# A change to a kernel

A Trainium2 kernel in raw Bass. Each change is traced through the code before it is run; then its result is given, and at the end why.

## The inputs

From the reference program:

~~~python
D_MODEL = 1024
BATCH = 1
SEQ = 128
DEPTH = 2
DEC_BATCH = 1
DEC_SEQ = 1024
PAST_LEN = 128
GRID_W = 64
N_MIXERS = 2
EXPAND = 2
D_INNER = EXPAND * D_MODEL
N_HEADS = 8
HEAD_DIM = D_INNER // (2 * N_HEADS)
V_DIM = 2 * HEAD_DIM
AXIS_DIM = HEAD_DIM // 2
ROPE_BASE = 10000.0
N_FOURIER_GROUPS = 8
FOURIER_GROUP_DIM = D_INNER // N_FOURIER_GROUPS
N_FOURIER_LAYERS = (DEPTH + 1) // 2
N_ATTN_LAYERS = DEPTH // 2
Q_BLOCK = 128
EPS = 1e-6
LAMBDA_STD = 0.1
kernel_name = 'hybrid_fnet_diffattn_dit_step'
_drawn_inputs = setup_inputs
def setup_inputs(seed: int = 0) -> dict:
    key = jax.random.key(seed)
    ks = jax.random.split(key, 19)
    nrm = jax.random.normal
    f32 = jnp.float32
    return {
        'x_prompt': nrm(ks[0], (BATCH, SEQ, D_MODEL), f32),
        'x_sample': nrm(ks[1], (DEC_BATCH, DEC_SEQ, D_MODEL), f32),
        'cache_k': nrm(ks[2], (DEC_BATCH, N_ATTN_LAYERS, PAST_LEN, N_HEADS, 2 * HEAD_DIM), f32),
        'cache_v': nrm(ks[3], (DEC_BATCH, N_ATTN_LAYERS, PAST_LEN, N_HEADS, V_DIM), f32),
        'c': nrm(ks[4], (DEC_BATCH, D_MODEL), f32),
        'c_ctx': nrm(ks[5], (D_MODEL,), f32),
        'norm_g': 1.0 + 0.01 * nrm(ks[6], (DEPTH, D_MODEL), f32),
        'w_ada': 0.5 * D_MODEL ** -0.5 * nrm(ks[7], (DEPTH, D_MODEL, 3 * D_MODEL), f32),
        'b_ada': 0.01 * nrm(ks[8], (DEPTH, 3 * D_MODEL), f32),
        'w_in_fourier': D_MODEL ** -0.5 * nrm(ks[9], (N_FOURIER_LAYERS, D_MODEL, 2 * D_INNER), f32),
        'w_out_fourier': D_INNER ** -0.5 * nrm(ks[10], (N_FOURIER_LAYERS, D_INNER, D_MODEL), f32),
        'w_in_attn': D_MODEL ** -0.5 * nrm(ks[11], (N_ATTN_LAYERS, D_MODEL, 4 * D_INNER), f32),
        'w_out_attn': D_INNER ** -0.5 * nrm(ks[12], (N_ATTN_LAYERS, D_INNER, D_MODEL), f32),
        'lam_q1': LAMBDA_STD * nrm(ks[13], (N_ATTN_LAYERS, HEAD_DIM), f32),
        'lam_k1': LAMBDA_STD * nrm(ks[14], (N_ATTN_LAYERS, HEAD_DIM), f32),
        'lam_q2': LAMBDA_STD * nrm(ks[15], (N_ATTN_LAYERS, HEAD_DIM), f32),
        'lam_k2': LAMBDA_STD * nrm(ks[16], (N_ATTN_LAYERS, HEAD_DIM), f32),
        'subln_g': 1.0 + 0.01 * nrm(ks[17], (N_ATTN_LAYERS, V_DIM), f32),
        'final_norm_g': 1.0 + 0.01 * nrm(ks[18], (D_MODEL,), f32),
    }
def setup_inputs(seed=0):
    import zlib
    import numpy as np
    out = dict(_drawn_inputs(seed))
    spreads = {}
    factors = {'cache_k': 7.531,
     'cache_v': 6.55,
     'norm_g': 5.907,
     'b_ada': 4.032,
     'lam_q1': 64.0,
     'lam_k1': 64.0,
     'lam_q2': 7.231,
     'lam_k2': 7.907,
     'subln_g': 63.831,
     'final_norm_g': 32.638}
    for name, (base, spread) in spreads.items():
        noise = np.random.default_rng([zlib.crc32(name.encode()), seed]).standard_normal(out[name].shape)
        drawn = base * np.exp(spread * noise) if base else spread * noise
        out[name] = __import__('jax').numpy.asarray(drawn.astype(out[name].dtype))
    for name, factor in factors.items():
        out[name] = (out[name] * factor).astype(out[name].dtype)
    return out
~~~

## The kernel

This version passes the check below. Parts that the changes do not touch are left out, as marked.

~~~python
import math
from contextlib import ExitStack
import numpy as np
import concourse.bass as bass
from concourse import mybir
F32 = mybir.dt.float32
F32R = mybir.dt.float32r
ALU = mybir.AluOpType
ACT = mybir.ActivationFunctionType
AX = mybir.AxisListType
P = 128
D = 1024
DT = D // P
NS = 1024
NP = 128
T = NS + NP
CH = 384
NCH = T // CH
TT = T // P
# ... lines 20 to 22 left out
UC = 256
PAST = 128
KEYS = NS + PAST
QT = NS // P
QUAD = 4 * P
HIGH = 168448
SLOTS = 578
# ... lines 30 to 33 left out
LAM_INIT = 0.8 - 0.6 * math.exp(-0.3 * 1)
SCALE = float(P) ** -0.5
BANK = 512
def split3(ap):
    return ap.rearrange("p (a b) -> p a b", a=NCH)
# ... lines 39 to 50 left out
class InverseRms:
    def __init__(self, sh, sem, ps, name, first, stop, sum_bank, banks):
        self.sh, self.ps, self.first, self.stop, self.sum_bank, self.banks = sh, ps, first, stop, sum_bank, banks
        self.summed, self.rooted, self.inverted, self.spread, self.done = (
            sem(f"{name}_rms_{n}") for n in ("summed", "rooted", "inverted", "spread", "done"))
    def factor(self):
        return self.sh.rms[:, self.first:self.stop]
    def sums(self, pe):
# ... lines 59 to 69 left out
    def root(self, act):
        act.wait_ge(self.summed, 1)
        act.activation(self.factor(), self.ps[:, self.sum_bank, self.first:self.stop], ACT.Sqrt, bias=self.sh.eps[:, 0:1],
                       scale=1.0 / D).then_inc(self.rooted, 1)
# ... lines 74 to 85 left out
        self.q, self.k, at = [], [], sh.base
# ... lines 87 to 110 left out
class ProjectTiles:
    def __init__(self, nc, sh, w_src):
        def tile(name, shape, offset, dt=F32R):
            return nc.alloc_sbuf_tensor_at(f"p1_{name}", shape, dt, offset=sh.base + offset)
        self.w_src = w_src
# ... lines 116 to 119 left out
        at = {(0, 1): (73728, 79872), (0, 0): (86016, 104448), (1, 0): (92160, 110592), (1, 1): (98304, 116736)}
        self.quarter = {key: tuple(tile(f"h{key[0]}{key[1]}_{part}", [P, DT // 2, CH], offset)
                                   for part, offset in zip(("hi", "lo"), offsets)) for key, offsets in at.items()}
        self.w_raw = tile("w_raw", [P, 2, DT * UC], 122880, F32)
        self.w = [[tile(f"w{s}_{part}", [P, DT, UC], offset + 8192 * k) for k, part in enumerate(("hi", "lo"))]
                  for s, offset in enumerate((139264, 49152))]
        self.x_in = [nc.alloc_semaphore(f"p1_x_in{c}") for c in range(NCH)]
        self.t_done, self.h_hi_done, self.h_lo_done = (nc.alloc_semaphore(f"p1_{n}") for n in ("t_done", "h_hi_done", "h_lo_done"))
        self.t_summed = nc.alloc_semaphore("p1_t_summed")
        self.raw_in = [nc.alloc_semaphore(f"p1_raw_in{s}") for s in range(2)]
# ... lines 130 to 138 left out
    def load_x(self, eng, x_src, c):
        tok = slice(c * CH, (c + 1) * CH)
# ... lines 141 to 146 left out
    def split_hi(self, act, n, b, s=0, rows=slice(0, DT)):
        cols = slice(b * P, (b + 1) * P)
        act.wait_ge(self.raw_in[n % 2], 16 * (n // 2) + 16)
        act.copy(self.w[s][0][:, rows, cols], self.raw(n)[:, rows, cols]).then_inc(self.w_hi_done, 1)
    def split_lo(self, dve, n, b, count, s=0, rows=slice(0, DT)):
        cols = slice(b * P, (b + 1) * P)
        dve.wait_ge(self.w_hi_done, count)
        dve.tensor_tensor(self.w[s][1][:, rows, cols], self.raw(n)[:, rows, cols],
                          self.w[s][0][:, rows, cols].bitcast(F32), ALU.subtract).then_inc(self.w_lo_done, 1)
class OutTiles:
    NR = 4
    AHEAD_D, LATE_D = (slice(0, 5), slice(7, 8)), slice(5, 7)
    def __init__(self, nc, sh, layer):
# ... lines 160 to 162 left out
        self.w_raw = tile("w_raw", [P, 2, D], 186368)
# ... lines 164 to 166 left out
        self.sq = tile("sq", [P, CH], 203776)
        self.y_in = [nc.alloc_semaphore(f"o{layer}_y_in{s}") for s in range(self.NR)]
        self.w_in = [nc.alloc_semaphore(f"o{layer}_w_in{s}") for s in range(2)]
        self.x_out = [nc.alloc_semaphore(f"o{layer}_x_out{d}") for d in range(DT)]
    def begin(self, nc, sh, layer):
        w_at, y_at = ((49152, 0), (0, 131072))[layer]
        def at(name, shape, offset):
            return nc.alloc_sbuf_tensor_at(f"o{layer}_{name}", shape, F32R, offset=sh.base + offset)
        self.w = at("w", [P, DT, 2, ET, P], w_at)
        self.y_hi, self.y_lo = at("y_hi", [P, ET, CH], y_at), at("y_lo", [P, ET, CH], y_at + 24576)
        self.w_hi_done, self.w_lo_done, self.y_hi_done, self.y_lo_done = (
            nc.alloc_semaphore(f"o{layer}_{n}") for n in ("w_hi_done", "w_lo_done", "y_hi_done", "y_lo_done"))
        if layer == 1:
            self.ahead_hi, self.ahead_lo = (nc.alloc_semaphore(f"o{layer}_{n}") for n in ("ahead_hi", "ahead_lo"))
    def raw(self, e, ds):
        return self.w_raw[:, e % 2, :].rearrange("p (d c) -> p d c", c=P)[:, ds, :]
    def w_hi(self, act, e, ds=slice(0, DT)):
        act.wait_ge(self.w_in[e % 2], 16 * (e // 2 + 1))
        act.copy(self.w[:, ds, 0, e, :], self.raw(e, ds)).then_inc(self.w_hi_done, 1)
    def w_lo(self, dve, e, ds=slice(0, DT)):
        dve.wait_ge(self.w_hi_done, e + 1)
        dve.tensor_tensor(self.w[:, ds, 1, e, :], self.raw(e, ds), self.w[:, ds, 0, e, :].bitcast(F32),
                          ALU.subtract).then_inc(self.w_lo_done, 1)
    def ahead_w_hi(self, act, e):
        act.wait_ge(self.w_in[e % 2], 16)
        for ds in self.AHEAD_D:
            act.copy(self.w[:, ds, 0, e, :], self.raw(e, ds)).then_inc(self.ahead_hi, 1)
    def ahead_w_lo(self, dve, e):
        for k, ds in enumerate(self.AHEAD_D):
            dve.wait_ge(self.ahead_hi, 2 * e + k + 1)
            dve.tensor_tensor(self.w[:, ds, 1, e, :], self.raw(e, ds), self.w[:, ds, 0, e, :].bitcast(F32),
                              ALU.subtract).then_inc(self.ahead_lo, 1)
    def first_y_hi(self, act, e):
        act.wait_ge(self.y_in[e % self.NR], 16)
        act.copy(self.y_hi[:, e, :], self.y_raw[:, e % self.NR, :]).then_inc(self.y_hi_done, 1)
    def first_y_lo(self, dve, e):
        dve.wait_ge(self.y_hi_done, e + 1)
        dve.tensor_tensor(self.y_lo[:, e, :], self.y_raw[:, e % self.NR, :], self.y_hi[:, e, :].bitcast(F32),
                          ALU.subtract).then_inc(self.y_lo_done, 1)
    def load_y(self, eng, y_src, k, c, e):
        eng.dma_start(self.y_raw[:, k % self.NR, :], y_src[e][:, c * CH:(c + 1) * CH]).then_inc(self.y_in[k % self.NR], 16)
    def load_w(self, eng, w_src, e):
        eng.dma_start(self.w_raw[:, e % 2, :], w_src[e]).then_inc(self.w_in[e % 2], 16)
    def load(self, eng, y_src, w_src):
        for e in range(self.NR):
            self.load_y(eng, y_src, e, 0, e)
            if e < 2:
                self.load_w(eng, w_src, e)
XW = 1156
class FoldTiles:
    def __init__(self, nc, sh):
        self.x = nc.alloc_sbuf_tensor_at("f_x", [P, DT, XW], F32, offset=sh.base + 152384)
        self.w_raw = nc.alloc_sbuf_tensor_at("f_w_raw", [P, 3, 2, QUAD], F32, offset=sh.base + 36992)
        self.stored = [nc.alloc_semaphore(f"p0_stored{s}") for s in range(2)]
        self.raw_in = [nc.alloc_semaphore(f"f_raw_in{s}") for s in range(3)]
    def rows(self, k):
        d, odd = k % DT, k // DT
        return self.x[:, d, SLOTS * odd:SLOTS * (odd + 1)]
    def load_w(self, eng, w_u, j, q, d):
        eng.dma_start(self.w_raw[:, j % 3].rearrange("p a b -> p (a b)"), w_u[q, d]).then_inc(self.raw_in[j % 3], 16)
def modulated_gate(nc, sh, fold, x_in, cond, w_ada, b_ada, norm_g, lam_in, subln, final_g, ident, w_src, g_d, w_u):
    with ExitStack() as ctx:
        def at(name, shape, offset, dt=F32):
            return nc.alloc_sbuf_tensor_at(f"g_{name}", shape, dt, offset=sh.base + offset)
# ... lines 231 to 241 stand in the diff
        stage = at("stage", [P, 2, T], 139392)
        sums = at("sums", [P, 8 * DT], 148608)
        cnd = at("cond", [P, DT, 2], 148864)
        lam4, lam2, elam = at("lam4", [P, 4], 148928), at("lam2", [P, 2], 148960), at("elam", [P, 2], 148992)
# ... lines 246 to 261 stand in the diff
        ones_set = sem("ones_set")
        subln_done, lam_prod, lam_mm, lam_exp, lam_done = (sem(n) for n in ("subln_done", "lam_prod", "lam_mm", "lam_exp", "lam_done"))
        sq_done = sem("sq_done")
        ss_step = sem("ss_step")
        rms_summed, rms_rooted, rms_inverted, rms_spread, rms_done = (
            sem(f"rms_{n}") for n in ("summed", "rooted", "inverted", "spread", "done"))
        t_done = sem("t_done")
        h_hi_done = sem("h_hi_done")
        h_lo_done = sem("h_lo_done")
        shifted = sem("shifted")
        fold_step = sem("fold_step")
        raw_in = [sem(f"raw_in{s}") for s in range(2)]
        hi_ready = [sem(f"hi_ready{s}") for s in range(2)]
        lo_ready = [sem(f"lo_ready{s}") for s in range(2)]
        proj_done = sem("proj_done")
        drained = [sem(f"drained{s}") for s in range(2)]
        stored = fold.stored
        wada_in = [sem(f"wada_in{s}") for s in range(2)]
        weighed_done = sem("weighed_done")
        sum_turned = sem("sum_turned")
# ... lines 282 to 289 stand in the diff
        PER = DT
        GROUPS = len(SUM_UNITS) * PER
        def sum_bank(group):
            return 3 + 4 * (group % 2)
        def wada_total(r):
            return 16 * (r // 2 + 1) if r < DT else 8 * DT + 32 * ((r - DT) // 2 + 1)
        block = ctx.enter_context(nc.Block())
        def banks(b):
            return ps[:, 4 * b:4 * b + NCH, 0:CH]
        @block.sync
# ... lines 300 to 314 stand in the diff
                    sp.dma_start(wada[:, s, :], w_ada[1, row][:, 0:2 * D]).then_inc(wada_in[s], 16)
                else:
                    sp.dma_start(wada[:, s, 0:D], w_ada[1, row][:, 2 * D:3 * D]).then_inc(wada_in[s], 16)
                    sp.dma_start(wada[:, s, D:2 * D], w_ada[0, row][:, 2 * D:3 * D]).then_inc(wada_in[s], 16)
            sp.wait_ge(mod_mm, 1)
            for r in range(2):
                load_wada(r)
            for n in range(H):
                if n + 2 < H:
                    sp.wait_ge(lo_ready[n % 2], n // 2 + 1)
                    sp.dma_start(w_raw[:, n % 2, :], w_src[n + 2]).then_inc(raw_in[n % 2], 16)
                for r in HALF_ROWS[n]:
                    if r + 2 < 2 * DT:
                        sp.wait_ge(weighed_done, r + 1)
                        load_wada(r + 2)
                if n == H - 1:
                    sp.wait_ge(weighed_done, 2 * DT)
                    for j in range(3):
                        fold.load_w(sp, w_u, j, 0, j)
                for b in range(2):
                    sp.wait_ge(drained[b], n + 1)
                    sp.dma_start(g_d[2 * n + b], stage[:, b, :]).then_inc(stored[b], 16)
        @block.tensor
        def _(pe):
            pe.wait_ge(ones_set, 2)
            pe.wait_ge(silu_done, 1)
            for k in range(DT):
                pe.wait_ge(wada0_in[k], 16)
                for q in range(NQ):
                    mm = pe.matmul(ps[0:2, q, :], sh.cond[:, k, :], wada0[:, k, q * BANK:(q + 1) * BANK],
                                   start=(k == 0), stop=(k == DT - 1))
                if k == DT - 1:
                    mm.then_inc(mod_mm, 1)
# ... lines 348 to 370 stand in the diff
                if group >= 2:
                    pe.wait_ge(summed, group - 1)
                for m in range(4):
                    j, c = (4 * group + m) // 2 % (2 * DT), m % 2
# ... lines 375 to 401 stand in the diff
                                mm = product(n, b, d, j, c, a, xv)
                        if d == DT - 1:
                            mm.then_inc(proj_done, 1)
                        if n in SUM_UNITS and b == 0:
                            turn_sums(PER * SUM_UNITS.index(n) + d)
        @block.scalar
# ... lines 408 to 414 stand in the diff
                act.activation(sq[:, k % 2, :], x[:, k, 0:T], ACT.Square).then_inc(sq_done, 1)
            act.wait_ge(lam_mm, 1)
            act.activation(elam[:, :], ps[:, LAM, 0:2], ACT.Exp).then_inc(lam_exp, 1)
            def split_hi(n):
                act.wait_ge(raw_in[n % 2], 16 * (n // 2) + 16)
                if n >= 2:
# ... lines 421 to 476 stand in the diff
            dve.wait_ge(mod_biased, 1)
# ... lines 478 to 507 stand in the diff
                if row == 0:
                    if r > 0:
                        dve.wait_ge(sum_turned, PER)
                    for c in range(2):
                        op = dve.tensor_scalar(weighed[:, c, :], wada[:, s, :], sh.cond[:, row, c:c + 1], None, ALU.mult)
                else:
                    dve.wait_ge(weighed_done, r)
                    for c in range(2):
                        op = dve.scalar_tensor_tensor(weighed[:, c, :], wada[:, s, :], sh.cond[:, row, c:c + 1],
                                                      weighed[:, c, :], ALU.mult, ALU.add)
                op.then_inc(weighed_done, 1)
            def add_up(group):
                dve.wait_ge(sum_turned, group + 1)
                dve.tensor_reduce(sums[:, 4 * group:4 * group + 4], ps[:, sum_bank(group), :].rearrange("p (a b) -> p a b", b=P),
                                  AX.X, ALU.add).then_inc(summed, 1)
            steps = [0]
            def step(op):
                steps[0] += 1
                op.then_inc(fold_step, 1)
            def settle():
                dve.wait_ge(fold_step, steps[0])
            def fold_tile(d):
                dve.wait_ge(shifted, d + 1)
                settle()
                h = x[:, d, :]
                signs = ((ALU.add, ALU.subtract), (ALU.subtract, ALU.add))
                for odd, (sign, other) in enumerate(signs):
                    one, late = first[:, odd, :], rest[:, odd, :]
# ... lines 536 to 538 left out
                step(dve.tensor_copy(first[:, 0, 0:257:256], h[:, 0:768:767]))
                step(dve.tensor_copy(rest[:, 0, 1:66:64], h[:, 1024:1152:127]))
                settle()
                step(dve.tensor_copy(first[:, 1, 256:257], first[:, 1, 128:129]))
                step(dve.tensor_copy(rest[:, 0, 0:1], first[:, 0, 128:129]))
                settle()
                for odd, (sign, other) in enumerate(signs):
                    two = fold.rows(DT * odd + d)
                    up = first[:, odd, :].rearrange("p (a b) -> p a b", b=257)[:, :, 0:P]
                    down = first[:, odd, 1:513].rearrange("p (a b) -> p a b", b=256)[:, :, 255:127:-1]
                    step(dve.tensor_tensor(two[:, 0:256].rearrange("p (a b) -> p a b", b=P), up, down, sign))
                    step(dve.tensor_tensor(two[:, 256:512].rearrange("p (a b) -> p a b", b=P), up, down, other))
                    step(dve.tensor_copy(two[:, 512:578], rest[:, odd, :]))
            for n in range(1, H):
                if n + 1 < H:
                    split_lo(n + 1)
# ... lines 555 to 567 stand in the diff
            dve.tensor_tensor(sh.mod[:, 0, 2 * DT:3 * DT], by_tile[:, 3 * DT:4 * DT],
                              sh.bias[:, 0, 2 * DT:3 * DT], ALU.add).then_inc(modulated, 1)
            dve.wait_ge(biased, 1)
            scale = sh.mod[:, 1, DT:2 * DT]
            dve.scalar_tensor_tensor(scale, scale, 1.0, sh.norm_g[:, 1], ALU.add, ALU.mult).then_inc(modulated, 1)
        @block.gpsimd
        def _(pool):
            pool.memset(sh.ones[:, :], 1.0).then_inc(ones_set, 1)
            pool.memset(sh.eps[:, :], EPS).then_inc(ones_set, 1)
def project(nc, sh, tiles, x_src, x_stored, rope, out, kept_d, past, ahead, heads):
    LAYER = 1
    ROPE, GATE = 2 * H, H
    UNITS = ROPE + GATE
    EVENTS = ("first", "sixth", "near_near", "seventh", "fifth", "far_near", "near_far", "late0", "late1")
    SUMS = ("second", "third", "far_far", "far_near", "near_far")
    def made(n, event):
        return 1 + int(event == "late1") if n == 0 else 2 + len(EVENTS) * (n - 1) + EVENTS.index(event) + 1
    def value_made(j, at):
        return made(UNITS - 1, "late1") + TT * j + at + 1
    def moved(n, event):
        return 4 if n == 0 else 4 + 3 * (n - 1) + ("near_near", "late0", "late1").index(event) + 1
    def summed(n, event):
        return len(SUMS) * (n - 1) + SUMS.index(event) + 1
# ... lines 591 to 596 left out
    with ExitStack() as ctx:
        def at(name, shape, offset, dt=F32):
            return nc.alloc_sbuf_tensor_at(f"p1_{name}", shape, dt, offset=sh.base + offset)
        def sem(name):
            return sh.own(nc.alloc_semaphore(f"p1_{name}"))
# ... lines 602 to 604 left out
        made_x = [at(f"made{s}", [P, 2, T], 49152 + 9216 * s) for s in range(2)]
        turned = at("turned", [P, 2, T], 67584)
# ... lines 607 to 627 left out
        ps = ctx.enter_context(nc.psum_tensor("p1_ps", [P, 8, BANK], F32))
# ... lines 629 to 634 left out
        PIECES = [(slice(0, NS - 2 * CH), 0), (slice(NS - 2 * CH, CH), 1)]
        STEPS = [(c, d) for c in range(NCH) for d in range(DT)]
        x_in = [sh.own(semaphore) for semaphore in tiles.x_in]
        t_done, h_hi_done, h_lo_done = (sh.own(semaphore) for semaphore in (tiles.t_done, tiles.h_hi_done, tiles.h_lo_done))
# ... lines 639 to 641 left out
        raw_in = [sh.own(semaphore) for semaphore in tiles.raw_in]
# ... lines 643 to 648 left out
        proj_done = sem("proj_done")
# ... lines 650 to 656 left out
        lit, scaled = sem("lit"), sem("scaled")
        past_in, past_hi_done, past_lo_done, past_out = (sem(f"past_{n}") for n in ("in", "hi_done", "lo_done", "out"))
        drained = [sem(f"drained{s}") for s in range(2)]
# ... lines 660 to 676 left out
        def _(sp):
# ... lines 678 to 683 left out
            def store_turned(n):
                name = "qk"[n // H]
                for b in range(2):
                    sp.wait_ge(cut_hi_done, 2 * n + b + 1)
                    for c in range(2):
                        rows = slice(64 * c, 64 * c + 64)
# ... lines 690 to 692 left out
                for b in range(2):
                    sp.wait_ge(cut_lo_done, 2 * n + b + 1)
                    for c in range(2):
                        rows = slice(64 * c, 64 * c + 64)
# ... lines 697 to 785 left out
        def _(pe):
# ... lines 787 to 794 left out
            def product(bank, left, right, first, stop):
                for i, ((w_hi, w_lo), (x_hi, x_lo)) in enumerate(zip(left, right)):
                    for j, (a, x) in enumerate(passes(w_hi, w_lo, x_hi, x_lo)):
                        mm = pe.matmul(ps[:, bank, 0:CH], a, x, start=(first and i == 0 and j == 0),
                                       stop=(stop and i == len(left) - 1 and j == 2), skip_group_check=True)
                return mm
# ... lines 801 to 843 left out
            def values(j):
                p, i = j % 2, j // 2
                w_hi, w_lo = tiles.w[p]
# ... lines 847 to 854 left out
                for at, t in enumerate(ORDER):
# ... lines 856 to 859 left out
                    tok = slice(t % 3 * P, t % 3 * P + P)
# ... lines 861 to 869 left out
            def own_attention(n, at, drained_ahead):
                s = n % 2
                if at == 0:
# ... lines 873 to 875 left out
                    for half in range(2):
                        for j, (a, x) in enumerate(passes(*(part[:, s, half, :] for part in own_qk[0]),
                                                          *(part[:, s, half, :] for part in own_qk[1]))):
                            mm = pe.matmul(ps[:, SCORE, half * P:(half + 1) * P], a, x, start=(j == 0), stop=(j == 2),
                                           skip_group_check=True)
# ... lines 881 to 904 left out
        def _(act):
            def mixed_hi(m):
# ... lines 907 to 911 left out
                for i in range(4):
                    bias = d_shift[:, i:i + 1] if m == 2 else sh.mod[:, LAYER, 4 + i, 0:1]
# ... lines 914 to 939 left out
            for d in range(DT):
                act.wait_ge(t_done, 2 * DT + d + 1)
                for tok, which in PIECES:
                    op = act.activation(tiles.late_hi[:, d, tok], tiles.x_late[:, d, tok], ACT.Identity,
                                        bias=sh.mod[:, LAYER, d, which:which + 1])
# ... lines 945 to 1053 left out
            def norm(d):
                if d == 0:
                    dve.wait_ge(inverse_rms.done, 1)
                    dve.wait_ge(x_in[NCH - 1], 16)
                for tok, which in PIECES:
                    x = tiles.x_late[:, d, tok]
                    op = dve.scalar_tensor_tensor(x, x, sh.mod[:, LAYER, DT + d, which:which + 1],
                                                  sh.ss[:, 2 * CH + tok.start:2 * CH + tok.stop], ALU.mult, ALU.mult)
                op.then_inc(t_done, 1)
            def low_half(d):
                dve.wait_ge(h_hi_done, 2 * DT + d + 1)
                for tok, which in PIECES:
                    op = dve.scalar_tensor_tensor(tiles.late_lo[:, d, tok], tiles.x_late[:, d, tok],
                                                  sh.mod[:, LAYER, d, which:which + 1],
                                                  tiles.late_hi[:, d, tok].bitcast(F32), ALU.add, ALU.subtract)
                op.then_inc(h_lo_done, 1)
# ... lines 1070 to 1125 left out
            def scale(n):
                for b in range(2):
                    dve.wait_ge(evicted, moved(n, f"late{b}"))
                    dve.wait_ge(lit, 2 * (n - ROPE) + b + 1)
                    x = made_x[n % 2][:, b, :]
                    dve.tensor_scalar(x, x, out["scale"][:, b:b + 1], None, ALU.mult).then_inc(scaled, 1)
# ... lines 1132 to 1229 left out
def fourier_mix(nc, sh, fold, w_u, w_ny, g_d, y_d, dft_tok, dft_chan, ahead):
    with ExitStack() as ctx:
        free = [nc.sbuf_base]
        def at(name, shape, dt, offset):
            return nc.alloc_sbuf_tensor_at(f"f_{name}", shape, dt, offset=offset)
# ... lines 1235 to 1240 left out
        def sem(name):
            return sh.own(nc.alloc_semaphore(f"f_{name}"))
# ... lines 1243 to 1247 left out
        w_raw = fold.w_raw
        w_sum, _ = own("w_sum", [P, 2, QUAD])
        w_hi, _ = own("w_hi", [P, 3, QUAD], F32R)
        w_lo, _ = own("w_lo", [P, 3, QUAD], F32R)
# ... lines 1252 to 1285 left out
        ps = ctx.enter_context(nc.psum_tensor("f_ps", [P, 8, BANK], F32))
        raw_in = [sh.own(semaphore) for semaphore in fold.raw_in]
# ... lines 1288 to 1315 left out
        sh.heads_stored = [(semaphore, 16 * H // 2) for semaphore in y_out]
# ... lines 1317 to 1328 left out
        cols = {}
# ... lines 1330 to 1341 left out
        PIECES = [("A", 0), ("A", 1), ("B", 0), ("B", 1)]
# ... lines 1343 to 1676 left out
def out_project(nc, sh, layer, y_src, w_src, x_src, x_dst, tiles, stored, y_out=None, following=None):
    with ExitStack() as ctx:
        def at(name, shape, offset, dt=F32):
            return nc.alloc_sbuf_tensor_at(f"o{layer}_{name}", shape, dt, offset=sh.base + offset)
        def sem(name):
            return sh.own(nc.alloc_semaphore(f"o{layer}_{name}"))
# ... lines 1683 to 1691 left out
        w_raw, y_raw, x, sq, NR = tiles.w_raw, tiles.y_raw, tiles.x, tiles.sq, tiles.NR
        ps = ctx.enter_context(nc.psum_tensor(f"o{layer}_ps", [P, 8, BANK], F32))
# ... lines 1694 to 1704 left out
        x_in = [sem(f"x_in{d}") for d in range(DT)]
# ... lines 1706 to 1840 left out
            def square(c, d):
                act.wait_ge(x_done, DT * c + d + 1)
                if c + d > 0:
                    act.wait_ge(ss_done, DT * c + d)
                act.activation(sq[:, :], x[d], ACT.Square).then_inc(sq_done, 1)
# ... lines 1846 to 1980 left out
def attention(nc, sh, keys_in, g_d, y_d, ahead, following):
    with ExitStack() as ctx:
        def sb(name, shape, dt=F32):
            return ctx.enter_context(nc.sbuf_tensor(f"a_{name}", shape, dt))
        def sem(name):
            return sh.own(nc.alloc_semaphore(f"a_{name}"))
        q, k, v = keys_in.q, keys_in.k, keys_in.v
        def at(name, shape, offset, dt=F32):
            return nc.alloc_sbuf_tensor_at(f"a_{name}", shape, dt, offset=sh.base + offset)
# ... lines 1990 to 1997 left out
        ps = ctx.enter_context(nc.psum_tensor("a_ps", [P, 8, BANK], F32))
# ... lines 1999 to 2023 left out
        STEPS = 2 * QT
# ... lines 2025 to 2206 left out
                def low_half(at_step, n):
                    if at_step is None:
                        return
                    i, m = at_step
                    tiles = GROUPS[n]
                    dve.wait_ge(at_hi_done, NG * (STEPS * i + m) + n + 1)
                    into = at_lo[:, tiles[0]:tiles[-1] + 1, :].rearrange("p a b -> p (a b)")
                    hi = at_hi[:, tiles[0]:tiles[-1] + 1, :].rearrange("p a b -> p (a b)").bitcast(F32)
                    dve.tensor_tensor(into, ps[:, TURN, 0:len(tiles) * P], hi, ALU.subtract).then_inc(at_lo_done, 1)
# ... lines 2216 to 2294 left out
        sh = Shared()
        sh.semaphores, sh.cleared = [], []
        def sb(name, shape):
            return ctx.enter_context(nc.sbuf_tensor(name, shape, F32))
        sh.ones = sb("ones", [P, P])
        sh.cond = sb("cond_silu", [P, DT, 2])
        sh.bias = sb("ada_bias", [P, 2, 3 * DT, 2])
        sh.norm_g = sb("norm_g_cols", [P, 2, DT, 2])
        sh.ident = sb("ident", [P, P])
        sh.rms = sb("rms", [P, TT])
        sh.eps = sb("eps", [P, 1])
        sh.mod = sb("mod", [P, 2, 3 * DT, 2])
        sh.ss = sb("ss", [P, T])
        sh.neg_lam = sb("neg_lam", [P, 1])
        sh.subln = sb("subln_col", [P, 2])
        sh.final_g = sb("final_g_col", [P, DT])
        sh.base = (nc.sbuf_base + 31) // 32 * 32
# ... lines 2312 to 2345 left out
    half = np.arange(NS // 4)
# ... lines 2347 to 2359 left out
    tok = frequencies()[0]
# ... lines 2361 to 2373 left out
    norm, norm_ctx = 1.0 / math.sqrt(NS * UC), 1.0 / math.sqrt(NP * UC)
# ... lines 2375 to 2395 left out
    half, axis, f = np.meshgrid(np.arange(2), np.arange(2), np.arange(32), indexing="ij")
    first = (half * P + axis * 64 + f).reshape(-1)
# ... lines 2398 to 2419 left out
    mirror, rows = mirror_order(), rows_of_half()
# ... lines 2421 to 2462 left out
~~~

## The check

Each version is built for the chip and then run in the instruction-level simulator with its race detector on. The run must end, and the outputs must be finite and agree with the reference within bounds. A version can fail by a data race, a semaphore race, a deadlock, NaN or inf, wrong values, a read of memory that it has not written, or a refusal by the build. The simulator fills memory that was never written with NaN and refuses most reads of bytes that still belong to an earlier tile.

## Change 1, to the kernel above

~~~diff
--- before.py
+++ after.py
@@ -231,11 +231,11 @@
         def sem(name):
             return sh.own(nc.alloc_semaphore(f"g_{name}"))
         wada0 = at("wada0", [P, DT, 2 * D], 0)
-        sq = at("sq", [P, 2, T], 65536)
+        sq = at("sq", [P, 2, T], 189376)
         rows = at("rows", [2, 2 * D], 74752)
-        h_hi = at("h_hi", [P, DT, T], 0, F32R)
-        wada = at("wada", [P, 2, 2 * D], 36992)
-        h_lo = at("h_lo", [P, DT, T], 53376, F32R)
+        h_hi = at("h_hi", [P, DT, T + 2], 0, F32R)
+        wada = at("wada", [P, 2, 2 * D], 36928)
+        h_lo = at("h_lo", [P, DT, T + 2], 53312, F32R)
         w_raw = at("w_raw", [P, 2, DT * UC], 90240)
         w_hi = at("w_hi", [P, 2, DT, UC], 106624, F32R)
         w_lo = at("w_lo", [P, 2, DT, UC], 123008, F32R)
@@ -246,16 +246,19 @@
         x = fold.x
         first = sh.ss[:, 0:2 * 514].rearrange("p (a b) -> p a b", b=514)
         rest = at("rest", [P, 2, SLOTS - 512], 149024)
+        lift = at("lift", [P, 2, 2], 149568)
         weighed = at("weighed", [P, 2, 2 * D], 189376)
         NQ = 2 * D // BANK
         ps = ctx.enter_context(nc.psum_tensor("g_ps", [P, 8, BANK], F32))
-        TURNED, LAM, SUMS, SPREAD = 4, 5, 7, (5, 6, 7)
+        TURNED, LAM, SUMS, SPREAD = 4, 5, 3, (7, 3, 7)
         cond_in, small_in = sem("cond_in"), sem("small_in")
         wada0_in = [sem(f"wada0_in{k}") for k in range(DT)]
         x_tile_in = [sem(f"x_in{k}") for k in range(DT)]
         silu_done = sem("silu_done")
         mod_mm = sem("mod_mm")
-        row_out = sem("row_out")
+        row_out = [sem(f"row_out{k}") for k in range(2)]
+        shift_split = sem("shift_split")
+        scaled = [sem(f"scaled{s}") for s in range(2)]
         mod_turned = sem("mod_turned")
         mod_biased = sem("mod_biased")
         mod_ready = sem("mod_ready")
@@ -282,8 +285,10 @@
         summed = sem("summed")
         biased = sem("biased")
         modulated = sem("modulated")
-        PIECES = [[(slice(0, CH), 0)], [(slice(CH, 2 * CH), 0)], [(slice(2 * CH, NS), 0), (slice(NS, T), 1)]]
-        STEPS = [(c, d) for c in range(NCH) for d in range(DT)]
+        PIECES = [(slice(0, NS), 0), (slice(NS, T), 1)]
+        NORMS = [(), (0, 1, 2), (3, 4, 5), (6, 7), (), (), (), ()]
+        def wide(c):
+            return slice(c * CH, c * CH + (CH + 2 if c == NCH - 1 else CH))
         HALF_ROWS = [(), (0, 1, 2), (3, 4, 5), (6, 7), (8, 9), (10, 11, 12), (13, 14, 15), ()]
         FOLDS = [(), (), (0,), (1, 2, 3), (4,), (5,), (6,), (7,)]
         SUM_UNITS = (4, 7)
@@ -300,15 +305,15 @@
         def _(sp):
             sp.dma_start(cnd[:], cond).then_inc(cond_in, 16)
             sp.dma_start(wada0[:, 0, :], w_ada[0, 0][:, 0:2 * D]).then_inc(wada0_in[0], 16)
-            sp.dma_start(x[:, 0, 0:T], x_in[0]).then_inc(x_tile_in[0], 16)
             for dst, src in ((lam4, lam_in), (sh.subln, subln), (sh.final_g, final_g), (sh.ident, ident),
                              (sh.bias, b_ada), (sh.norm_g, norm_g)):
                 sp.dma_start(dst[:], src).then_inc(small_in, 16)
             for k in range(1, DT):
                 sp.dma_start(wada0[:, k, :], w_ada[0, k][:, 0:2 * D]).then_inc(wada0_in[k], 16)
+            sp.dma_start(w_raw[:, 0, :], w_src[0]).then_inc(raw_in[0], 16)
+            for k in range(DT):
                 sp.dma_start(x[:, k, 0:T], x_in[k]).then_inc(x_tile_in[k], 16)
-            for s in range(2):
-                sp.dma_start(w_raw[:, s, :], w_src[s]).then_inc(raw_in[s], 16)
+            sp.dma_start(w_raw[:, 1, :], w_src[1]).then_inc(raw_in[1], 16)
             def load_wada(r):
                 p, row, s = r // DT, r % DT, r % 2
                 if p == 0:
@@ -348,23 +353,27 @@
                 if k == 2:
                     pe.wait_ge(lam_prod, 1)
                     pe.matmul(ps[:, LAM, 0:2], sh.ones[:, :], lam2[:, :], start=True, stop=True).then_inc(lam_mm, 1)
-            pe.wait_ge(ss_step, DT)
-            for t in range(TT):
-                mm = pe.matmul(ps[:, SUMS, t:t + 1], sh.ss[:, t * P:(t + 1) * P], sh.ones[:, 0:1],
-                               start=(t == 0), stop=True, skip_group_check=True)
-            mm.then_inc(rms_summed, 1)
             for j in range(2 * DT):
                 if j * P % BANK == 0:
-                    pe.wait_ge(row_out, j * P // BANK + 1)
+                    q = j * P // BANK
+                    pe.wait_ge(row_out[q % 2], q // 2 + 1)
                 mm = pe.transpose(ps[:, TURNED, 2 * j:2 * j + 2], rows[:, j * P:(j + 1) * P], sh.ident[0:2, 0:2])
             mm.then_inc(mod_turned, 1)
-            pe.wait_ge(rms_inverted, 1)
-            pe.wait_ge(lam_exp, 1)
-            for t in range(TT):
-                c, m = t // NCH, t % NCH
-                mm = pe.transpose(ps[:, SPREAD[c], m * P:(m + 1) * P], sh.rms[:, t:t + 1].to_broadcast([P, P]), sh.ident[:, :])
-                if m == NCH - 1:
-                    mm.then_inc(rms_spread, 1)
+            def square_sums():
+                pe.wait_ge(ss_step, DT)
+                for t in range(TT):
+                    mm = pe.matmul(ps[:, SUMS, t:t + 1], sh.ss[:, t * P:(t + 1) * P], sh.ones[:, 0:1],
+                                   start=(t == 0), stop=True, skip_group_check=True)
+                mm.then_inc(rms_summed, 1)
+            def spread(c):
+                if c == 0:
+                    pe.wait_ge(rms_inverted, 1)
+                if c == 2:
+                    pe.wait_ge(rms_done, 1)
+                for m in range(NCH):
+                    t = NCH * c + m
+                    mm = pe.transpose(ps[:, SPREAD[c], m * P:(m + 1) * P], sh.rms[:, t:t + 1].to_broadcast([P, P]), sh.ident[:, :])
+                mm.then_inc(rms_spread, 1)
             def turn_sums(group):
                 if group % PER == 0:
                     pe.wait_ge(weighed_done, DT * (group // PER) + DT)
@@ -375,27 +384,33 @@
                     mm = pe.transpose(ps[:, sum_bank(group), m * P:(m + 1) * P], weighed[:, c, j * P:(j + 1) * P], sh.ident[:, :])
                 mm.then_inc(sum_turned, 1)
             def product(n, b, d, j, c, a, xv):
-                return pe.matmul(ps[:, 4 * b + c, 0:CH], a, xv[:, c * CH:(c + 1) * CH],
+                return pe.matmul(ps[:, 4 * b + c, 0:CH + 2 if c == NCH - 1 else CH], a, xv[:, wide(c)],
                                  start=(d == 0 and j == 0), stop=(d == DT - 1 and j == 2))
             def operands(s, b, d):
                 cols = slice(b * P, (b + 1) * P)
                 return passes(w_hi[:, s, d, cols], w_lo[:, s, d, cols], h_hi[:, d, :], h_lo[:, d, :])
-            pe.wait_ge(rms_done, NCH)
-            pe.wait_ge(row_out, NQ)
-            pe.wait_ge(mod_ready, 1)
             pe.wait_ge(lo_ready[0], 1)
-            for k, (c, d) in enumerate(STEPS):
-                pe.wait_ge(h_lo_done, k + 1)
+            pe.wait_ge(shift_split, 2)
+            pe.wait_ge(lam_exp, 1)
+            for d in range(DT):
+                pe.wait_ge(h_lo_done, d + 1)
                 for b in range(2):
                     for j, (a, xv) in enumerate(operands(0, b, d)):
-                        mm = product(0, b, d, j, c, a, xv)
-                    if k == len(STEPS) - 1:
+                        for c in range(NCH):
+                            mm = product(0, b, d, j, c, a, xv)
+                    if d == DT - 1:
                         mm.then_inc(proj_done, 1)
+                if d == 4:
+                    square_sums()
+                if d == 6:
+                    spread(0)
+                    spread(1)
+            spread(2)
             for n in range(1, H):
                 s = n % 2
                 pe.wait_ge(lo_ready[s], n // 2 + 1)
                 for b in range(2):
-                    pe.wait_ge(drained[b], n)
+                    pe.wait_ge(scaled[b], n)
                     for d in range(DT):
                         for j, (a, xv) in enumerate(operands(s, b, d)):
                             for c in range(NCH):
@@ -408,7 +423,7 @@
         def _(act):
             act.wait_ge(cond_in, 16)
             act.activation(sh.cond[:], cnd[:], ACT.Silu).then_inc(silu_done, 1)
-            for k in range(DT):
+            def square(k):
                 act.wait_ge(x_tile_in[k], 16)
                 if k >= 2:
                     act.wait_ge(ss_step, k - 1)
@@ -421,56 +436,64 @@
                     act.wait_ge(proj_done, 2 * (n - 1))
                 act.copy(w_hi[:, n % 2].rearrange("p d c -> p (d c)"), w_raw[:, n % 2, :]).then_inc(hi_ready[n % 2], 1)
             split_hi(0)
+            for k in range(3):
+                square(k)
+            act.wait_ge(mod_mm, 1)
+            for q in (1, 3):
+                act.copy(rows[:, q * BANK:(q + 1) * BANK], ps[0:2, q, :]).then_inc(row_out[1], 1)
+            act.wait_ge(mod_ready, 1)
+            for d in range(DT):
+                act.wait_ge(x_tile_in[d], 16)
+                for tok, m in PIECES:
+                    op = act.activation(h_hi[:, d, tok], x[:, d, tok], ACT.Identity, scale=sh.mod[:, 0, DT + d, m:m + 1])
+                op.then_inc(h_hi_done, 1)
+                if d == 0:
+                    act.copy(h_hi[:, :, T:T + 2], sh.mod[:, 0, 0:DT, :]).then_inc(shift_split, 1)
+                if d + 3 < DT:
+                    square(d + 3)
+            split_hi(1)
             act.wait_ge(rms_summed, 1)
             act.activation(sh.rms[:, :], ps[:, SUMS, 0:TT], ACT.Sqrt, bias=sh.eps[:, 0:1],
                            scale=1.0 / D).then_inc(rms_rooted, 1)
             for c in range(NCH):
                 act.wait_ge(rms_spread, c + 1)
                 act.copy(sh.ss[:, c * CH:(c + 1) * CH], ps[:, SPREAD[c], 0:CH]).then_inc(rms_done, 1)
-            for k, (c, d) in enumerate(STEPS):
-                act.wait_ge(t_done, k + 1)
-                for tok, m in PIECES[c]:
-                    op = act.activation(h_hi[:, d, tok], x[:, d, tok], ACT.Identity, bias=sh.mod[:, 0, d, m:m + 1])
-                op.then_inc(h_hi_done, 1)
-                if k == DT:
-                    split_hi(1)
             for n in range(H):
                 if 1 <= n < H - 1:
                     split_hi(n + 1)
-                if n in (1, 2):
-                    act.wait_ge(h_lo_done, len(STEPS))
-                    for d in range(DT // 2 * (n - 1), DT // 2 * n):
-                        for m, tok in enumerate((slice(0, NS), slice(NS, T))):
-                            op = act.activation(x[:, d, tok], x[:, d, tok], ACT.Identity, bias=sh.mod[:, 0, d, m:m + 1])
-                        op.then_inc(shifted, 1)
+                for d in NORMS[n - 1] if n > 0 else ():
+                    act.wait_ge(t_done, d + 1)
+                    for tok, m in PIECES:
+                        op = act.activation(x[:, d, tok], x[:, d, tok], ACT.Identity, bias=sh.mod[:, 0, d, m:m + 1])
+                    op.then_inc(shifted, 1)
                 for b in range(2):
-                    if n > 0:
-                        act.wait_ge(stored[b], 16 * n)
-                    act.wait_ge(proj_done, 2 * n + b + 1)
-                    act.activation(split3(stage[:, b, :]), banks(b), ACT.Silu).then_inc(drained[b], 1)
+                    act.wait_ge(scaled[b], n + 1)
+                    for tok, m in PIECES:
+                        op = act.activation(stage[:, b, tok], stage[:, b, tok], ACT.Silu, bias=lift[:, b, m:m + 1])
+                    op.then_inc(drained[b], 1)
         @block.vector
         def _(dve):
             dve.wait_ge(small_in, 16 * 6)
             dve.tensor_tensor(lam2[:, :], lam4[:, 0:4:2], lam4[:, 1:4:2], ALU.mult).then_inc(lam_prod, 1)
             dve.tensor_scalar(sh.subln[:, :], sh.subln[:, :], 1.0 - LAM_INIT, None, ALU.mult).then_inc(subln_done, 1)
-            for k in range(DT):
+            def add_square(k):
                 dve.wait_ge(sq_done, k + 1)
                 if k == 0:
                     dve.tensor_copy(sh.ss[:, :], sq[:, 0, :]).then_inc(ss_step, 1)
                 else:
                     dve.wait_ge(ss_step, k)
                     dve.tensor_tensor(sh.ss[:, :], sh.ss[:, :], sq[:, k % 2, :], ALU.add).then_inc(ss_step, 1)
-            dve.wait_ge(mod_mm, 1)
-            for q in range(NQ):
-                dve.tensor_copy(rows[:, q * BANK:(q + 1) * BANK], ps[0:2, q, :]).then_inc(row_out, 1)
             def split_lo(n):
                 dve.wait_ge(hi_ready[n % 2], n // 2 + 1)
                 dve.tensor_tensor(w_lo[:, n % 2].rearrange("p d c -> p (d c)"), w_raw[:, n % 2, :],
                                   w_hi[:, n % 2].rearrange("p d c -> p (d c)").bitcast(F32),
                                   ALU.subtract).then_inc(lo_ready[n % 2], 1)
             split_lo(0)
-            dve.wait_ge(rms_rooted, 1)
-            dve.reciprocal(sh.rms[:, :], sh.rms[:, :]).then_inc(rms_inverted, 1)
+            for k in range(2):
+                add_square(k)
+            dve.wait_ge(mod_mm, 1)
+            for q in (0, 2):
+                dve.tensor_copy(rows[:, q * BANK:(q + 1) * BANK], ps[0:2, q, :]).then_inc(row_out[0], 1)
             dve.wait_ge(mod_turned, 1)
             dve.tensor_tensor(sh.mod[:, 0, 0:2 * DT, :], ps[:, TURNED, 0:4 * DT].rearrange("p (j c) -> p j c", c=2),
                               sh.bias[:, 0, 0:2 * DT, :], ALU.add).then_inc(mod_biased, 1)
@@ -478,30 +501,40 @@
             sc = sh.mod[:, 0, DT:2 * DT, :]
             dve.scalar_tensor_tensor(sc, sc, 1.0, sh.norm_g[:, 0], ALU.add, ALU.mult).then_inc(mod_ready, 1)
             dve.wait_ge(mod_ready, 1)
-            def norm(k):
-                c, d = STEPS[k]
+            def low_half(d):
+                dve.wait_ge(h_hi_done, d + 1)
+                for tok, m in PIECES:
+                    op = dve.scalar_tensor_tensor(h_lo[:, d, tok], x[:, d, tok], sh.mod[:, 0, DT + d, m:m + 1],
+                                                  h_hi[:, d, tok].bitcast(F32), ALU.mult, ALU.subtract)
+                op.then_inc(h_lo_done, 1)
+            for d in range(DT):
+                low_half(d)
                 if d == 0:
-                    dve.wait_ge(rms_done, c + 1)
-                for tok, m in PIECES[c]:
+                    dve.wait_ge(shift_split, 1)
+                    dve.tensor_tensor(h_lo[:, :, T:T + 2], sh.mod[:, 0, 0:DT, :], h_hi[:, :, T:T + 2].bitcast(F32),
+                                      ALU.subtract).then_inc(shift_split, 1)
+                for k in ((2, 3), (4,), (5,), (6,), (7,), (), (), ())[d]:
+                    add_square(k)
+            split_lo(1)
+            dve.wait_ge(rms_rooted, 1)
+            dve.reciprocal(sh.rms[:, :], sh.rms[:, :]).then_inc(rms_inverted, 1)
+            dve.wait_ge(lam_exp, 1)
+            dve.scalar_tensor_tensor(sh.neg_lam[:, :], elam[:, 1:2], -LAM_INIT, elam[:, 0:1],
+                                     ALU.add, ALU.subtract).then_inc(lam_done, 1)
+            dve.wait_ge(rms_done, NCH)
+            def scale(n, b):
+                dve.wait_ge(proj_done, 2 * n + b + 1)
+                if n > 0:
+                    dve.wait_ge(stored[b], 16 * n)
+                dve.tensor_tensor(split3(stage[:, b, :]), banks(b), split3(sh.ss[:, :]), ALU.mult)
+                dve.tensor_copy(lift[:, b, :], ps[:, 4 * b + NCH - 1, CH:CH + 2]).then_inc(scaled[b], 1)
+            def norm(d):
+                for tok, m in PIECES:
                     op = dve.scalar_tensor_tensor(x[:, d, tok], x[:, d, tok], sh.mod[:, 0, DT + d, m:m + 1], sh.ss[:, tok],
                                                   ALU.mult, ALU.mult)
                 op.then_inc(t_done, 1)
-            def low_half(k):
-                c, d = STEPS[k]
-                dve.wait_ge(h_hi_done, k + 1)
-                for tok, m in PIECES[c]:
-                    op = dve.scalar_tensor_tensor(h_lo[:, d, tok], x[:, d, tok], sh.mod[:, 0, d, m:m + 1],
-                                                  h_hi[:, d, tok].bitcast(F32), ALU.add, ALU.subtract)
-                op.then_inc(h_lo_done, 1)
-            for k in range(len(STEPS) + 1):
-                if k < len(STEPS):
-                    norm(k)
-                if k > 0:
-                    low_half(k - 1)
-            split_lo(1)
-            dve.wait_ge(lam_exp, 1)
-            dve.scalar_tensor_tensor(sh.neg_lam[:, :], elam[:, 1:2], -LAM_INIT, elam[:, 0:1],
-                                     ALU.add, ALU.subtract).then_inc(lam_done, 1)
+            scale(0, 0)
+            scale(0, 1)
             def weigh(r):
                 row, s = r % DT, r % 2
                 dve.wait_ge(wada_in[s], wada_total(r))
@@ -555,13 +588,17 @@
                 if n in SUM_UNITS:
                     for k in range(PER):
                         add_up(PER * SUM_UNITS.index(n) + k)
+                for d in NORMS[n]:
+                    norm(d)
                 for r in HALF_ROWS[n]:
                     weigh(r)
                 if n == 1:
                     step(dve.memset(first[:, 1, 0:1], 0.0))
                     step(dve.memset(rest[:, 1, :], 0.0))
+                scale(n, 0)
                 for d in FOLDS[n]:
                     fold_tile(d)
+                scale(n, 1)
             dve.wait_ge(summed, GROUPS)
             by_tile = sums[:, :].rearrange("p (j c) -> p j c", c=2)
             dve.tensor_tensor(sh.mod[:, 1], by_tile[:, 0:3 * DT], sh.bias[:, 1], ALU.add).then_inc(biased, 1)
~~~

### Trace

1. The diff, hunk by hunk.
 - Buffers: `sq` moves to 189376; `h_hi` and `h_lo` gain two columns (rows of 1154); `wada` 36928, `h_lo` 53312; new `lift` at 149568, 16 bytes.
 - PSUM constants: `SUMS` 7 to 3, `SPREAD` (5,6,7) to (7,3,7).
 - Semaphores: `row_out` becomes a pair; new `shift_split`, `scaled[2]`.
 - Tables: `PIECES` is two token ranges; `NORMS` and `wide` are added.
 - SP: `w_src[0]` is loaded before the x tiles.
 - PE: square sums and spreads become functions called inside projection 0, `spread(2)` right after it; `product` is 386 wide for c=2; later units wait on `scaled`.
 - ACT: squares interleave with `h_hi`; rows 1 and 3 are drained here; x shifts follow `NORMS`; Silu runs in place on `stage` with bias `lift`.
 - DVE: `low_half` uses x times scale; `scale(n, b)` multiplies PSUM by `sh.ss`; `norm(d)` moves into the unit loop.

2. Does the space still fit together? `h_hi` is 8·1154·4 = 36928, `wada` 36928..53312, `h_lo` 53312..90240, where `w_raw` starts. `fold.w_raw` at 36992 lies over `wada` and is loaded only after `weighed_done` 16. `rest` ends at 149552, `lift` occupies 149568..149584. `sq` (189376..198592) starts where `fold.x` ends (152384+36992) and lies under `weighed`. The first `weigh` on DVE follows `rms_rooted`, which follows `rms_summed`, which follows `ss_step` 8, so the last `sq` read is over. `rows` (74752..82944) lies inside `h_lo`; DVE writes `h_lo` only after `mod_turned`. Closed.

3. Are the rows and the modulation ordered? DVE drains q=0,2 onto `row_out[0]`, ACT drains q=1,3 onto `row_out[1]`. PE waits for q=0..3: [0]≥1, [1]≥1, [0]≥2, [1]≥2. Each wait has one producing engine. `h_hi` overwrites `wada0` after ACT's wait on `mod_mm`. For `shift_split`, ACT makes 1, DVE waits for 1 and then makes 2, and PE waits for 2; DVE's own increment cannot meet its own earlier wait. Closed.

4. Can the squares and the halves lock up? ACT does squares 0..2, then at d=0 `h_hi`, the shift columns and square 3 (needs `ss_step` 2, made before DVE's loop). At d=1 square 4 needs `ss_step` 3, made by DVE at d=0 from square 2. At d=4 square 7 needs 6, made at DVE d=2. DVE at d=4 adds square 7, giving `ss_step` 8. PE's `square_sums` after d=4 then proceeds. ACT does `split_hi(1)`, then the root; DVE does `split_lo(1)`, then the reciprocal; PE after d=6 finds `rms_inverted`. No cycle.

5. PSUM banks. Projection uses 0..2 and 4..6. Banks 0..3 are drained by the `row_out` waits; bank 4 is read before `h_lo_done` 1, because DVE waits `mod_biased`; bank 5 is covered by PE's `lam_exp` wait. `square_sums` uses bank 3, read by the root before `rms_inverted`; spread(0) uses 7, spread(1) uses 3, spread(2) uses 7 after `rms_done` 1. By the Trainium skill's PSUM page a starting matmul clears bits only in its own bank, so the open projection groups in other banks survive. The 386 columns fit a bank of 512. Closed.

6. Is the algebra right? Columns 1152 and 1153 hold the shift for m=0,1, so bank 4b+2 columns 384..385 hold W·shift. `stage` = acc·rms, then Silu adds `lift[:, b, m]`. This matches the gate of `x·scale·rms + shift` provided that `sh.ss` holds the factor whenever `scale` runs.

7. `stage`/`lift` handshake. `scale(n,b)` waits `proj_done` 2n+b+1 and `stored[b]` 16n; the store follows `drained`, so ACT has finished with `stage` and `lift`. PE's `scaled[b]` ≥ n follows both PSUM reads, the increment being on the later DVE instruction. At n=1: DVE `split_lo(2)` needs ACT `split_hi(2)`, needing `proj_done` 2 and `raw_in[0]` 32. At n=2, `fold_tile(0)` needs `shifted` 1, which ACT makes in its n=2 turn before it waits for `scaled[0]` 3. At n=7, fold 7 needs `shifted` 8, made at ACT n=4. No deadlock.

8. Who else writes `sh.ss` while `scale` and `norm` need it? The unchanged line reads `first = sh.ss[:, 0:2 * 514].rearrange("p (a b) -> p a b", b=514)`. The fold scratch is therefore columns 0..1027 of the very factor buffer. The removed code finished all use of the factors before the unit loop; now `scale(n, ·)` for n=1..7 and `norm` for d=0..7 read them inside it.

9. The first collision, on DVE at n=1: `step(dve.memset(first[:, 1, 0:1], 0.0))` writes `sh.ss` column 514 and increments `fold_step`. Then `memset(rest)`, then `scale(1, 0)`, whose `tensor_tensor` reads `split3(sh.ss[:, :])`, column 514 included (c=1 covers 384..767). Its waits are `proj_done` ≥ 3 and `stored[0]` ≥ 16. Does either imply `fold_step` 1? `proj_done` 3 comes from PE after `lo_ready[1]` and `scaled[0]` 1, and the store comes from `drained[0]` 1; all of these can occur before the memset. No `settle()` stands between.

10. Does program order on one engine suffice? The Trainium skill's VectorE page says the DRAIN does not make a same-engine read-after-write safe and names a semaphore as a remedy. It also found an intervening op enough in its measurement, and the `rest` memset intervenes. That is a measurement rather than a semaphore edge. The kernel itself guards such pairs (`settle()`, `wait_ge(mod_biased, 1)`, `wait_ge(weighed_done, r)`), so a detector that goes by semaphores sees an unordered write and read.

11. Even if ordered, the value is gone: column 514 reads 0, so token 514's gate in unit 1 becomes Silu(lift) alone. `norm` for d=3..7, at n=2 and n=3, multiplies that token by 0. From n=2 `fold_tile(0)` overwrites columns 0..1027 with folded x, and `scale(2, 1)` and all later ones multiply by that. The outputs would certainly be wrong, though finite.

12. Ranking. Steps 2 to 7 close. The reuse of `sh.ss` as `first` is fatal on every schedule. It is met first as an unguarded DVE write and read of column 514 in unit 1, during the run, before any output is compared. The forecast is a data race there, with wrong values as the alternative if same-engine order is accepted.

Verdict before the run: it fails with a data race (chance of passing: 3 in 100).

### Result

The version failed with a data race.

~~~text
RaceCondition: Single-core race (core 0)
READ(ss) without proper synchronization with prior op WRITE(ss) which is DVE instruction #53, but this READ is only synchronized with DVE instructions through #50.
Prior Instruction I-1790 : DVE Memset out=[dt.float32@ss_set+514:[[1152, 128], [1, 1]]] mode=Const constant=0  update:S[g_fold_step]++1
Current Instruction I-1794 : DVE TensorTensor wait:S[p0_stored0]>=16 out=[dt.float32@g_stage_60_set:[[2304, 128], [1, 1152]]] in=[dt.float32@g_ps_set:[[4096, 128], [512, 3], [1, 384]], dt.float32@ss_set:[[1152, 128], [1, 1152]]] op=AluOpType.mult 
~~~

## Trying a fix

Steps 8 to 11 found it: instruction #53 is `dve.memset(first[:, 1, 0:1], 0.0)` at `ss_set+514`, I-1794 is `scale(1, 0)`, and `ss` is synchronized only through #50. The fold scratch needs bytes outside `sh.ss`; `w_raw` slot 0 is free after `split_lo(6)`.

~~~diff
--- before.py
+++ after.py
@@ -245,5 +245,5 @@
         lam4, lam2, elam = at("lam4", [P, 4], 148928), at("lam2", [P, 2], 148960), at("elam", [P, 2], 148992)
         x = fold.x
-        first = sh.ss[:, 0:2 * 514].rearrange("p (a b) -> p a b", b=514)
+        first = w_raw[:, 0, 0:2 * 514].rearrange("p (a b) -> p a b", b=514)
         rest = at("rest", [P, 2, SLOTS - 512], 149024)
         lift = at("lift", [P, 2, 2], 149568)
@@ -291,5 +291,5 @@
             return slice(c * CH, c * CH + (CH + 2 if c == NCH - 1 else CH))
         HALF_ROWS = [(), (0, 1, 2), (3, 4, 5), (6, 7), (8, 9), (10, 11, 12), (13, 14, 15), ()]
-        FOLDS = [(), (), (0,), (1, 2, 3), (4,), (5,), (6,), (7,)]
+        FOLDS = [(), (), (), (), (), (0, 1, 2), (3, 4, 5), (6, 7)]
         SUM_UNITS = (4, 7)
         PER = DT
@@ -593,5 +593,6 @@
                 for r in HALF_ROWS[n]:
                     weigh(r)
-                if n == 1:
+                if n == 5:
+                    dve.wait_ge(lo_ready[0], 4)
                     step(dve.memset(first[:, 1, 0:1], 0.0))
                     step(dve.memset(rest[:, 1, :], 0.0))
~~~

Slot 0 receives `w_src` tiles 0, 2, 4 and 6; the fourth `lo_ready[0]` increment follows both reads of the last one, so nothing else touches those bytes before the scratch does. `sh.ss` keeps its factors, and all eight folds still run, after `shifted` 8. No space is added. The remaining risk is a fault hidden behind this one, in the later scaling or the numerical agreement, since the run stopped in unit 1. Chance of passing: 84 in 100.

The patched version passed the check.

The pass confirms that the scratch can live in `w_raw` slot 0 from unit 5 on; the patched version was not run on a chip. It cures the fault, since `sh.ss` keeps its factors for `scale` and `norm`. It gives up the folds in units 2 to 4, beside those projections, and crowds all eight into units 5 to 7. No run tested `dve.wait_ge(lo_ready[0], 4)` alone, so its need is not proven.

## Why change 1 failed

The deciding rule is the check's: a read needs a synchronizing chain to the write, on the same engine too. The Trainium skill's VectorE page likewise denies that the DRAIN makes a same-engine read-after-write safe. Before the change, `norm(k)` used `sh.ss` ahead of the unit loop, and no printed line of that loop read factors from it. On a chip even perfect order would leave `scale(1, 0)` multiplying a token by 0 (not run).

The trace in hindsight. Steps 8 and 9 decided it: the first found the alias, the second the exact pair. The result settles step 10's doubt for the check: one intervening operation on the same engine did not count as synchronization.

Step 11 goes further than the printed lines in "overwrites columns 0..1027 with folded x": the printed fold copies write only columns 0, 256 and 770 of that range, and three lines are left out, so the full extent rests on unseen lines. Its forecasts of wrong values and of outputs that stay "finite" were not tested, since the run stopped at the race.

To carry over. When a change defers reads of a buffer into a loop, look for unchanged aliases of that buffer whose writes in the loop were safe only because the reads had finished earlier.
